# A change to a kernel

A Trainium2 kernel in Tile. Each change is traced through the code before it is run; then its result is given, and at the end why.

## The inputs

From the reference program:

~~~python
D_MODEL = 1024
BATCH = 1
SEQ = 256
DEPTH = 2
HEAD_DIM = 64
BLOCK = 128
A_Q_HEADS = 8
A_KV_HEADS = 2
A_WINDOW = 128
B_Q_HEADS = 8
B_KV_HEADS = 2
CMP_LEN = 32
CMP_STRIDE = 16
CMP_HIDDEN = 128
SLC_LEN = 64
N_SLC = 16
N_LOCAL_SLC = 2
B_WINDOW = 512
D_FF = 2816
CONV_WIDTH = 3
ROPE_THETA = 10000.0
EPS = 1e-6
TINY = 1e-30
A_WIDTH = A_Q_HEADS * HEAD_DIM
A_KV_WIDTH = A_KV_HEADS * HEAD_DIM
B_WIDTH = B_Q_HEADS * HEAD_DIM
B_KV_WIDTH = B_KV_HEADS * HEAD_DIM
N_NSA_GATES = 3 * B_Q_HEADS
IN_SIZES = (A_WIDTH, A_KV_WIDTH, A_KV_WIDTH,
            B_WIDTH, B_KV_WIDTH, B_KV_WIDTH, B_KV_WIDTH, B_KV_WIDTH, B_KV_WIDTH, B_KV_WIDTH,
            N_NSA_GATES, D_MODEL, D_MODEL)
IN_COLS = sum(IN_SIZES)
kernel_name = 'hybrid_swa_sink_nsa_convffn'
_drawn_inputs = setup_inputs
def setup_inputs(seed: int = 0) -> dict:
    key = jax.random.key(seed)
    ks = jax.random.split(key, 20)
    f32 = jnp.float32
    def nrm(k, shape, scale):
        return scale * jax.random.normal(k, shape, f32)
    x = nrm(ks[0], (BATCH, SEQ, D_MODEL), 1.0)
    positions = jnp.broadcast_to(jnp.arange(SEQ, dtype=jnp.int32)[None, :], (BATCH, SEQ))
    return {
        'x': x,
        'positions': positions,
        'attn_pre_gain': 1.0 + nrm(ks[1], (DEPTH, D_MODEL), 0.05),
        'attn_post_gain': 1.0 + nrm(ks[2], (DEPTH, D_MODEL), 0.05),
        'ffn_pre_gain': 1.0 + nrm(ks[3], (DEPTH, D_MODEL), 0.05),
        'ffn_post_gain': 1.0 + nrm(ks[4], (DEPTH, D_MODEL), 0.05),
        'w_in': nrm(ks[5], (DEPTH, D_MODEL, IN_COLS), D_MODEL ** -0.5),
        'attn_sinks': nrm(ks[6], (DEPTH, A_Q_HEADS), 1.0),
        'cmp_pos_emb': nrm(ks[7], (DEPTH, 2, CMP_LEN, HEAD_DIM), 0.1),
        'cmp_w1': nrm(ks[8], (DEPTH, 2, CMP_LEN * HEAD_DIM, CMP_HIDDEN), (CMP_LEN * HEAD_DIM) ** -0.5),
        'cmp_b1': nrm(ks[9], (DEPTH, 2, CMP_HIDDEN), 0.01),
        'cmp_w2': nrm(ks[10], (DEPTH, 2, CMP_HIDDEN, HEAD_DIM), CMP_HIDDEN ** -0.5),
        'w_branch_a': nrm(ks[11], (DEPTH, A_WIDTH, D_MODEL), A_WIDTH ** -0.5),
        'w_branch_b': nrm(ks[12], (DEPTH, B_WIDTH, D_MODEL), B_WIDTH ** -0.5),
        'w_out': nrm(ks[13], (DEPTH, D_MODEL, D_MODEL), D_MODEL ** -0.5),
        'ffn_w_up': nrm(ks[14], (DEPTH, D_MODEL, 2 * D_FF), D_MODEL ** -0.5),
        'ffn_conv_w': nrm(ks[15], (DEPTH, CONV_WIDTH, 2 * D_FF), CONV_WIDTH ** -0.5),
        'ffn_conv_b': nrm(ks[16], (DEPTH, 2 * D_FF), 0.01),
        'ffn_w_down': nrm(ks[17], (DEPTH, D_FF, D_MODEL), D_FF ** -0.5),
    }
def setup_inputs(seed=0):
    import zlib
    import numpy as np
    out = dict(_drawn_inputs(seed))
    spreads = {}
    factors = {'cmp_b1': 5.087, 'ffn_conv_b': 4.811}
    for name, (base, spread) in spreads.items():
        noise = np.random.default_rng([zlib.crc32(name.encode()), seed]).standard_normal(out[name].shape)
        drawn = base * np.exp(spread * noise) if base else spread * noise
        out[name] = __import__('jax').numpy.asarray(drawn.astype(out[name].dtype))
    for name, factor in factors.items():
        out[name] = (out[name] * factor).astype(out[name].dtype)
    return out
~~~

## The kernel

This version passes the check below. Parts that the changes do not touch are left out, as marked.

~~~python
import heapq
import math
from contextlib import ExitStack, nullcontext
import concourse.bass as bass
import concourse.tile as tile
from concourse import mybir
from concourse._compat import with_exitstack
F32 = mybir.dt.float32
F32R = mybir.dt.float32r
I32 = mybir.dt.int32
AF = mybir.ActivationFunctionType
ALU = mybir.AluOpType
AX = mybir.AxisListType
P = 128
T = 256
D = 1024
KD = D // P
DEPTH = 2
DFF = 2816
NJ = DFF // P
# ... lines 21 to 37 left out
def r32(ap):
    return ap.bitcast(F32)
IN_TILES = [(0, 512), (512, 512), (1536, 512), (2048, 280), (1024, 512), (2328, 384), (2712, 384), (3096, 512), (3608, 512)]
MANUAL = None
MANUAL0 = {mybir.EngineType.PE, mybir.EngineType.DVE, mybir.EngineType.Activation}
PLAN = {'A': (23, 24, 24, 34), 'B0': (39, 43), 'B1': (49, 53, 58, 64), 'C': 66, 'S': (56, 75)}
DL = {'qa0': 2, 'qa1': 13, 'ka': 6, 'qb0': 8, 'qr0': 8, 'qb1': 2, 'qr1': 4, 'cb0': 1, 'cb1': 3, 'ks': 1, 'kw': 6, 'pT': (3, 3, 2), 'pv': 4, 'hT': 1, 'ge': 3, 'pj': 4, 'cT': 5, 'cv': 9, 'yT': 1, 'h0': 5, 'h1': 4, 'uf': 0, 'x0': 3, 'x1': 3}
WARM = (6, 2, 3)
FIRST = [(0, 0), (1, 0), (0, 1), (1, 1), (0, 2), (1, 2), (0, 3), (1, 3)]
EARLY = {4: ("sg", 2), 6: ("sg", 2), 8: ("kB", 1)}
CMPI = (0, 0, 0, 0, 4, 6, 7, 8)
AH = (2, 2, 2, 3, 2, 2, 2, 2, 2)
TG = True
TE = False
UD = ()
OA = False
# ... lines 54 to 61 left out
):
    nc = tc.nc
    act, dve, pool, pe = nc.scalar, nc.vector, nc.gpsimd, nc.tensor
    cp = ctx.enter_context(tc.tile_pool(name="cp", bufs=1))
    wp = ctx.enter_context(tc.tile_pool(name="wp", bufs=4))
    ap_ = ctx.enter_context(tc.tile_pool(name="ap", bufs=1))
    sp = ctx.enter_context(tc.tile_pool(name="sp", bufs=4))
    ps = ctx.enter_context(tc.tile_pool(name="ps", bufs=2, space=bass.MemoryType.PSUM))
    if MANUAL:
        ctx.enter_context(tc.manual_schedule(engines=MANUAL))
# ... lines 72 to 75 left out
    def bank(tag):
        return ps.tile([P, 512], F32, tag=tag, name=nm(tag))
    def k4(dt=F32):
        return sp.tile([P, D], dt, tag="k4", bufs=3, name=nm("k4"))
# ... lines 80 to 83 left out
    def small(tag, w, bufs=4, dt=F32):
        return sp.tile([P, w], dt, tag=tag, bufs=bufs, name=nm(tag))
    def big8(tag, bufs):
        return ap_.tile([P, KD, T], F32R, tag=tag, bufs=bufs, name=nm(tag))
    def halves(ap):
        return [ap[:, 0:512], ap[:, 512:1024]]
    def copy(dst, src, scale=1.0):
        return act.activation(dst, src, AF.Copy, scale=scale)
    def sub(dst, a, b):
        return dve.tensor_tensor(dst, a, b, ALU.subtract)
# ... lines 94 to 98 left out
    def later(n, fn):
        at(clock[0] + n, fn)
# ... lines 101 to 103 left out
    def part(fn):
        fn()
        clock[0] += 1
        run_due()
# ... lines 108 to 111 left out
    class Stream:
        def __init__(self):
            self.specs, self.loaded, self.made, self.used, self.front = [], {}, {}, 0, 0
            self.room = {}
        def add(self, src, a, b, tag="w", ahead=2):
            self.specs.append((src, a, b, tag, ahead))
            return len(self.specs) - 1
        def load(self, i):
            src, a, b, tag, _ = self.specs[i]
            st = self.room.pop(i, None)
            if st is None:
                st = wp.tile([P, a, b], F32, tag="st", bufs=4, name=nm("st"))
            nc.sync.dma_start(st, src)
            self.loaded[i] = st, a, b, tag
        def early(self, i, tag, bufs):
            both = ap_.tile([P, 2, 2, 512], F32, tag=tag, bufs=bufs, name=nm("early"))
            self.room[i], self.room[i + 1] = both[:, 0], both[:, 1]
        def make(self, i=None):
            i = self.front if i is None else i
            if i < len(self.specs):
                self.high(i)()
        def high(self, i):
            if i not in self.loaded:
                self.load(i)
            st, a, b, tag = self.loaded.pop(i)
            both = None
            if tag == "w":
                hi = wp.tile([P, a, b], F32R, tag="wh", name=nm("wh"))
                lo = wp.tile([P, a, b], F32R, tag="wl", name=nm("wl"))
            elif tag in ("q8", "kB"):
                both = ap_.tile([P, 2, a, b], F32R, tag=tag, bufs=TAGS[tag], name=nm(tag))
                hi, lo = both[:, 0], both[:, 1]
            elif tag == "split":
                hi = ap_.tile([P, a, b], F32R, tag="kA", name=nm("kA"))
                lo = ap_.tile([P, a, b], F32R, tag="vbd", name=nm("vbd"))
            elif tag == "joint":
                both = wp.tile([P, a, 2, b], F32R, tag="wh", name=nm("wj"))
                hi, lo = both[:, :, 0], both[:, :, 1]
            else:
                hi = ap_.tile([P, a, b], F32R, tag=tag, bufs=TAGS[tag], name=nm(tag))
                lo = ap_.tile([P, a, b], F32R, tag=tag, bufs=TAGS[tag], name=nm(tag))
            copy(hi, st)
            def low():
                sub(lo, st, r32(hi))
                self.made[i] = (hi, lo, both)
                while self.front in self.made:
                    self.front += 1
            return low
        def next(self, a, b):
            while self.front < len(self.specs) and self.front <= self.used + self.specs[self.front][4]:
                self.make()
            assert self.specs[self.used][1:3] == (a, b), (self.used, self.specs[self.used][1:3], (a, b))
            self.used += 1
            return self.made[self.used - 1]
    TAGS = {"kB": 1, "sg": 2, "q8": 3}
    W = Stream()
    def stream_layer(l):
        off = 0
        jn = 0
        def joint(at_):
            nonlocal jn
            while jn < 8 and CMPI[jn] <= at_:
                W.add(cmp_w1[l, jn].rearrange("p (i h) -> p i h", i=4), 4, P, "joint")
                jn += 1
        for i, (c0, w) in enumerate(IN_TILES):
# ... lines 177 to 184 stand in the diff
        for wb in (w_branch_a, w_branch_b):
            v = wb[l].rearrange("(k p) n -> p k n", p=P)
            for n in range(2):
                for c in range(2):
# ... lines 189 to 199 stand in the diff
            if LAG <= j < NJ - 2:
                W.add(wd[:, j - LAG:j - LAG + 1, :], 1, D)
        for j in range(NJ - 4, NJ):
            early[l, j] = W.add(wd[:, j:j + 1, :], 1, D, {NJ - 1: "sg", NJ - 2: "kB"}.get(j, "w"))
    LAG = 2
    early = {}
    for l in range(DEPTH):
        stream_layer(l)
    X = cp.tile([P, 2, D], F32, name="X")
    xv = x[0].rearrange("(t p) d -> p t d", p=P)
    def gain_tile(which, l):
        g = ap_.tile([P, D], F32, tag="gain", bufs=2, name=nm("gain"))
# ... lines 212 to 221 left out
    for h in range(2):
        for t in range(2):
            act.dma_start(halves(X[:, t, :])[h], halves(xv[:, t, :])[h])
    for i in range(4):
        W.load(i)
    last_sq = [None]
    def table(fn):
        act.activation(small("warm", 1, 1), neg_half, fn)
    table(AF.Sin)
    def row_load(start, src):
        n = src.shape[0]
        i = 0
        while i < n:
            r = start + i
            c = min(n - i, P - r % P)
            nc.sync.dma_start(rows[r % P:r % P + c, r // P, :], src[i:i + c])
# ... lines 238 to 241 left out
    sink = cp.tile([P, DEPTH, 8], F32, name="sink")
    nc.sync.dma_start(sink, attn_sinks.partition_broadcast(P))
    for i, (tag, bufs) in EARLY.items():
        W.early(i, tag, bufs)
        W.load(i)
        W.load(i + 1)
# ... lines 248 to 257 left out
    nsink = cp.tile([P, DEPTH, 8], F32, name="nsink")
    vec = cp.tile([P, R_N], F32, name="vec")
    def load_vec(i0, i1):
        b = bank("T")
# ... lines 262 to 266 left out
    def cw(l, c, jj):
        o = R_CW + (l * 3 + c) * 44 + jj
        return vec[:, o:o + 1]
    def cb(l, jj):
        o = R_CB + l * 44 + jj
        return vec[:, o:o + 1]
    VT = [cp.tile([P, n * 64], F32R, name=f"VT{n}") for n in (17, 33)]
    for v in VT:
        pool.memset(r32(v), 0.0)
    tab = cp.tile([P, 4, 2, 64], F32, name="tab")
    def rope_tables():
        pf = small("r_pf", 2, 1)
# ... lines 279 to 281 left out
        for t in range(2):
            dve.tensor_scalar(r[:, t, :], freq, pf[:, t:t + 1], None, ALU.mult)
        dve.tensor_scalar(n, r, 1.0 / (2 * math.pi), MAGIC, ALU.mult, ALU.add)
# ... lines 285 to 288 left out
        for k in (c1, c2, c3):
            dve.scalar_tensor_tensor(r, n, -k, r, ALU.mult, ALU.add)
        dve.tensor_scalar(r, r, 3.1415925, -3.1415925, ALU.min, ALU.max)
        dve.scalar_tensor_tensor(n, r, -1.0, r, ALU.mult, ALU.max)
        dve.tensor_scalar(n, n, -1.0, math.pi / 2, ALU.mult, ALU.add)
        act.activation(s, r, AF.Sin)
        act.activation(c, n, AF.Sin)
        for i, f in ((0, -SCALE), (2, 1.0)):
            for h, g in ((0, -f), (1, f)):
                dd = slice(h * 32, h * 32 + 32)
                pool.tensor_scalar(tab[:, i, :, dd], c, f, None, ALU.mult)
                pool.tensor_scalar(tab[:, i + 1, :, dd], s, g, None, ALU.mult)
    def rstd_of(s2):
        r = small("rstd", 1, 8)
        pool.tensor_scalar(r, s2[:, 0:1], s2[:, 1:2], EPS, ALU.add, ALU.add)
        pool.tensor_tensor(r, r, neg_half, ALU.pow)
        return r
    def mean_sq(halves):
        s2 = small("s2", 2, 6)
        j = k4()
        for n, h in enumerate(halves):
            last_sq[0] = act.activation(j[:, n * 512:(n + 1) * 512], h, AF.Square, scale=1.0 / 32.0, accum_out=s2[:, n:n + 1])
        return s2
    def mm3(o, xh, xl, wh, wl, first, last):
        pe.matmul(o, xh, wh, start=first, stop=False, skip_group_check=True)
        pe.matmul(o, xh, wl, start=False, stop=False, skip_group_check=True)
        pe.matmul(o, xl, wh, start=False, stop=last, skip_group_check=True)
    def t4(src, dst_hi, dst_lo):
        b = bank("T")
        for k in range(4):
            pe.transpose(b[:, k * P:(k + 1) * P], src[:, k * P:(k + 1) * P], ident)
# ... lines 320 to 346 stand in the diff
    def first_T(t, h):
        b = bank("T")
        for k in range(4):
            pe.transpose(b[:, k * P:(k + 1) * P], X[:, t, (h * 4 + k) * P:(h * 4 + k + 1) * P], ident)
        m = k2().rearrange("p (k c) -> p k c", k=4)
        dve.tensor_tensor(m, b.rearrange("p (k c) -> p k c", k=4), gfirst[:, h * 4:h * 4 + 4, None].to_broadcast([P, 4, P]), ALU.mult)
        return m
    def first_split(t, h, m, pair):
        tk = slice(t * P, (t + 1) * P)
# ... lines 356 to 362 stand in the diff
        done = set()
        def products(t, c, bk, chs, w):
            todo = [(tt, p, k) for p in ((0, 0), (0, 1), (1, 0)) for tt in range(2) for k in range(2)] if c == 0 else \
                   [(t, p, k) for p in ((0, 0), (1, 0), (0, 1)) for k in range(2)]
            if c == 0:
                todo = todo[6 * t:6 * t + 6]
            for tt, (xp_, wp_), k in todo:
                tk = slice(tt * P, (tt + 1) * P)
                pe.matmul(bk[tt][:, :w], (xh, xl)[xp_][:, 2 * c + k, tk], chs[c][wp_][:, k, :],
                          start=(c == k == xp_ == wp_ == 0), stop=False, skip_group_check=True)
        def in_tile(i, tag, fin, tmajor=False, hooks={}):
            c0, w = IN_TILES[i]
            bk = [bank(tag) for _ in range(2)]
            chs = {}
            def go(t, c):
                if c not in chs:
                    chs[c] = W.next(2, w)
                ch = chs[c]
                tk = slice(t * P, (t + 1) * P)
                if first and i == 0 and c < 2:
                    products(t, c, bk, chs, w)
                    return
                for k in range(2):
                    kk = 2 * c + k
                    o, wh, wl = bk[t][:, :w], ch[0][:, k, :], ch[1][:, k, :]
                    if i == 2:
                        o = o.rearrange("p (y x d) -> p y x d", x=2, y=2)
                        wh, wl = [v.rearrange("p (x y d) -> p y x d", x=2, y=2) for v in (wh, wl)]
                    mm3(o, xh[:, kk, tk], xl[:, kk, tk], wh, wl, kk == 0, kk == 7)
                if c == 3:
# ... lines 393 to 400 stand in the diff
        rq = [None, None]
        last_exp = [None]
        def heads(b, c0, n):
            return b[:, c0:c0 + n * 64].rearrange("p (h d) -> p h d", h=n)
        def rope(src, t, q, h):
            cs, sn = (tab[:, 0, t], tab[:, 1, t]) if q else (tab[:, 2, t], tab[:, 3, t])
            d = k2()[:, 0:h * 64].rearrange("p (h d) -> p h d", h=h)
            e = k2()[:, 0:h * 64].rearrange("p (h d) -> p h d", h=h)
            dve.scalar_tensor_tensor(d, src, rs[t], cs[:, None, :].to_broadcast([P, h, 64]), ALU.mult, ALU.mult)
            for a, b in ((0, 32), (32, 0)):
                dve.scalar_tensor_tensor(e[:, :, a:a + 32], src[:, :, b:b + 32], rs[t],
                                         sn[:, None, a:a + 32].to_broadcast([P, h, 32]), ALU.mult, ALU.mult)
            dve.tensor_tensor(d, d, e, ALU.add)
            return d
        def stack_T(stk, dst, key, n):
            def fn():
                b = bank("T")
                for h in range(4):
                    pe.transpose(b[:, h * P:(h + 1) * P].bitcast(F32R), stk[:, h * P:(h + 1) * P], ident_r)
                copy(dst, b.rearrange("p (h c) -> p h c", h=4) if n == 0 else b.rearrange("p (g s c) -> p g s c", g=2, s=2))
                done.add(key)
            return fn
        def q_rot(qT, t, h0, src, key, delays, exp_after=None):
            d = rope(src, t, True, 4 * len(delays))
            for i, delay in enumerate(delays):
# ... lines 426 to 428 left out
                hi = copy(sv[:, :, 0, :], di)
                if exp_after is not None:
                    with tc.issue_after(hi.ins):
                        table(exp_after)
                    exp_after = None
                sub(sv[:, :, 1, :], di, r32(sv[:, :, 0, :]))
                h = h0 + 4 * i
                later(delay, stack_T(stk, qT[:, h:h + 4, t * P:(t + 1) * P], (key[0], t, h // 4), 0))
        def q_raw(qT, t, h0, src, key, delay):
            if rq[t] is None:
                rq[t] = small("rq", 1)
                pool.tensor_scalar(rq[t], rs[t], -SCALE, None, ALU.mult)
            stk = k2(F32R)
            sv = stk.rearrange("p (h a d) -> p h a d", h=4, a=2)
            copy(sv[:, :, 0, :], src, scale=rq[t])
            dve.scalar_tensor_tensor(sv[:, :, 1, :], src, rq[t], r32(sv[:, :, 0, :]), ALU.mult, ALU.subtract)
            later(delay, stack_T(stk, qT[:, h0:h0 + 4, t * P:(t + 1) * P], key, 0))
        def k_rot(t, src, dsts):
            d = rope(src, t, False, 2 * len(dsts))
            for i, (kT, key, delay) in enumerate(dsts):
# ... lines 449 to 451 left out
                copy(sv[:, :, 0], kb)
                sub(sv[:, :, 1], kb, r32(sv[:, :, 0]))
                later(delay, stack_T(stk, kT[:, :, :, t * P:(t + 1) * P], key, 1))
        def v_split(V, n, t, src, keys):
# ... lines 456 to 458 left out
            copy(vh, src, scale=rs[t])
            dve.scalar_tensor_tensor(vl, src, rs[t], r32(vh), ALU.mult, ALU.subtract)
            done.update(keys)
        qA, qB, qR = big8("q8", 3), big8("q8", 3), big8("q8", 3)
        kA = ap_.tile([P, 2, 2, T], F32R, tag="kA", name=nm("kA"))
        kB = ap_.tile([P, 2, 2, 2, T], F32R, tag="kB", name=nm("kB"))
        kS, kW = kB[:, 0], kB[:, 1]
        vA, vB = VT
        OB = [[None, None], [None, None]]
# ... lines 468 to 472 left out
        def fin_a(t, b):
# ... lines 474 to 479 left out
        def fin_c(t, b):
            q_rot(qB, t, 4, heads(b, 0, 4), ("qB", t, 1), (DL["qb1"],))
            q_raw(qR, t, 4, heads(b, 0, 4), ("qR", t, 1), DL["qr1"])
            for kd in range(2):
                kvd[t][kd] = k2()
                dv = kvd[t][kd][:, 0:256].rearrange("p (g a d) -> p g a d", g=2, a=2)
                src = heads(b, 256 + kd * 128, 2)
# ... lines 487 to 507 left out
        class Unit:
# ... lines 509 to 511 left out
            def scores(self):
                t, g, ns, nk = self.t, self.g, self.ns, self.nk
# ... lines 514 to 516 left out
                hp = 512 // w
                self.pt = (k4() if w > P else k2())[:, 0:4 * w].rearrange("p (h s c) -> p h s c", h=4, s=ns)
                self.mn, self.dn = small("mn", 4 * ns, 4), small("dn", 4 * ns, 4)
                for h0 in range(0, 4, hp):
# ... lines 521 to 527 left out
                    for h in range(hp):
                        for s in range(ns):
                            hh = h0 + h
# ... lines 531 to 537 left out
                            last_exp[0] = act.activation(self.pt[:, hh, s, :], sm[:, :nk], AF.Exp, bias=self.mn[:, i:i + 1],
                                           scale=-1.0, accum_out=self.dn[:, i:i + 1])
# ... lines 540 to 543 left out
            def probs_T(self):
                t, g, ns = self.t, self.g, self.ns
# ... lines 546 to 568 left out
            def values(self):
                t, g = self.t, self.g
                first = OB[self.br][g] is None
                if first:
                    OB[self.br][g] = bank("O")
                ov = OB[self.br][g].rearrange("p (k c) -> p k c", k=2)[:, :, t * P:(t + 1) * P]
                for s, kb, ph, pl in self.ph:
                    V = self.sets[s][1]
                    for par in range(2):
# ... lines 578 to 583 left out
                        first = False
# ... lines 585 to 666 left out
        def cmp_gelu(kd):
# ... lines 668 to 671 left out
            if kd == 0:
                hh = k1(F32R)[:, 0:64].rearrange("p (s c) -> p s c", s=2)
                copy(hh[:, 0], z3, scale=0.5)
                dve.scalar_tensor_tensor(hh[:, 1], z3, 0.5, r32(hh[:, 0]), ALU.mult, ALU.subtract)
            else:
                zv = z3.rearrange("p (g c) -> p g c", g=2)
                hh = k1(F32R).rearrange("p (s g r c) -> p s g r c", s=2, g=2, r=4)
# ... lines 679 to 709 left out
        def cmp_scores(t):
            kcs = cc["k"]
            assert all(("qR", t, i) in done for i in range(2))
            b = bank("S")
            for h in range(8):
                pe.matmul(b[:, h * 32:h * 32 + 32], qR[:, h, t * P:(t + 1) * P], kcs[:, h // 4].rearrange("p s c -> p (s c)"),
                          start=(h == 0), stop=True, skip_group_check=True)
# ... lines 717 to 720 left out
            dve.tensor_tensor(sm, bv[:, :, 0, :], mk[:, None, :].to_broadcast([P, 8, 16]), ALU.add)
            dve.tensor_tensor(sm, sm, bv[:, :, 1, :], ALU.add)
            mn, dn = small("cmn", 8, 2), small("cdn", 8, 2)
            dve.tensor_reduce(mn, sm, AX.X, ALU.min)
            dve.tensor_scalar(mn, mn, GUARD, None, ALU.min)
            dve.tensor_tensor(sm, mn[:, :, None].to_broadcast([P, 8, 16]), sm, ALU.subtract)
            last_exp[0] = act.activation(sm, sm, AF.Exp)
            dve.tensor_reduce(dn, sm, AX.X, ALU.add)
            dve.tensor_scalar(dn, dn, TINY, None, ALU.max)
            dve.tensor_tensor(dn, dn, GE[t][:, :, 0], ALU.mult)
            dve.reciprocal(dn, dn)
            dve.tensor_tensor(sm, sm, dn[:, :, None].to_broadcast([P, 8, 16]), ALU.mult)
        def cmp_probs_T():
            b = bank("T")
# ... lines 735 to 737 left out
            copy(ph, b[:, 0:256])
            sub(pl, b[:, 0:256], r32(ph))
# ... lines 740 to 755 left out
        for i, (s_, g) in enumerate(((sS, 0), (sS, 1), (sW, 0), (sW, 1))):
# ... lines 757 to 760 left out
        at(c + DL["cT"], cmp_probs_T)
        at(c + DL["cv"], cmp_values)
        for g in range(2):
            at(max(c + DL["cv"], e) + 1, lambda g=g: out_T(1, g))
        def sigmoids(n):
            with tc.issue_after(last_exp[0].ins):
                for t in range(2):
                    s = SG[t][:, n * D:(n + 1) * D]
                    act.activation(s, s, AF.Sigmoid)
        at(max(B(PLAN["S"][0]), B(max(PLAN["C"] + 1, PLAN["B1"][3])) + 1), lambda: sigmoids(0))
        at(max(B(PLAN["S"][1]), B(max(PLAN["C"] + 1, PLAN["B1"][3])) + 1), lambda: sigmoids(1))
        if first:
            with tc.manual_schedule(engines=MANUAL0):
# ... lines 774 to 780 stand in the diff
        cmp_w2_load(0)
        cmp_w2_load(1)
        in_tile(4, "mm", fin_c)
        in_tile(5, "mm", fin_gate(5))
        jn = [0]
        def joint(at_):
            while jn[0] < 8 and CMPI[jn[0]] <= at_:
                n = jn[0]
                jn[0] += 1
                if n % 4 == 3:
                    part(lambda: cmp_hidden(n))
                else:
                    cmp_hidden(n)
        in_tile(6, "mm", fin_gate(6), hooks={(t, c): [lambda p=2 * c + t: joint(p)] for t in range(2) for c in range(4)})
        joint(8)
        for i in range(7, 9):
            in_tile(i, "mm", fin_gate(i))
        gains["attn_post"] = gain_tile(attn_post_gain, l)
        yp = big8("x8", 2), big8("x8", 2)
        def branch(br):
            for n in range(2):
                ch = {}
                for t in range(2):
                    b = bank("mm" if n == 0 else "S")
                    def go(c):
                        if c not in ch:
                            ch[c] = W.next(2, 512)
                        for k in range(2):
                            kk = 2 * c + k
                            tk = slice(t * P, (t + 1) * P)
                            mm3(b, OT[br][:, kk, tk], OT[br][:, 4 + kk, tk], ch[c][0][:, k, :], ch[c][1][:, k, :], kk == 0, kk == 3)
                        if c == 1:
                            s = SG[t][:, br * D + n * 512:br * D + (n + 1) * 512]
                            dve.tensor_tensor(s, b, s, ALU.mult)
                            if br == 1:
                                ya = SG[t][:, n * 512:(n + 1) * 512]
                                dve.tensor_tensor(ya, ya, s, ALU.add)
                                tk = slice(t * P, (t + 1) * P)
                                later(DL["yT"], lambda: t4(ya, yp[0][:, n * 4:n * 4 + 4, tk], yp[1][:, n * 4:n * 4 + 4, tk]))
                    for c in range(2):
                        part(lambda: go(c))
# ... lines 822 to 831 stand in the diff
                ch[k] = W.next(1, D)
            w = ch[k]
# ... lines 834 to 862 stand in the diff
            gains["attn_pre"] = gain_tile(attn_pre_gain, l + 1)
        banks = {}
        def down_bank(t):
# ... lines 866 to 875 stand in the diff
        up_bank, up_w, gs, wdn = {}, {}, {}, {}
        def up(j, half, c0, c1):
            if j not in up_bank:
                up_bank[j] = bank("T" if j % 4 < 2 else "mm")
            if (j, half) not in up_w:
                up_w[j, half] = W.next(8, P)
            wh, wl, _ = up_w[j, half]
            o = up_bank[j][:, half * T + c0:half * T + c1]
            for k in range(8):
                pe.matmul(o, wh[:, k, :], hh[:, k, c0:c1], start=(k == 0), stop=False, skip_group_check=True)
                pe.matmul(o, wh[:, k, :], hl[:, k, c0:c1], start=False, stop=False, skip_group_check=True)
                pe.matmul(o, wl[:, k, :], hh[:, k, c0:c1], start=False, stop=(k == 7), skip_group_check=True)
        ga = {}
        def act_gate(j, half):
            if half == 0:
                ca = ga[j] = conv(up_bank[j], j, 0)
                act.activation(ca, ca, AF.Gelu_apprx_tanh)
                return
            ca = ga.pop(j)
            cv = conv(up_bank.pop(j), 22 + j, 1)
            dve.tensor_tensor(ca, ca, cv, ALU.mult)
            gh, gl = k1(F32R), k1(F32R)
            copy(gh, ca)
            sub(gl, ca, r32(gh))
            gs[j] = (gh, gl)
        def down(j, t, ns=(0, 1)):
            if j not in wdn:
                wdn[j] = W.next(1, D)
            wh, wl, _ = wdn[j]
            gh, gl = gs[j]
            bk = down_bank(t)
            tk = slice(t * P, (t + 1) * P)
            for n in ns:
                nn = slice(n * 512, (n + 1) * 512)
                mm3(bk[n], gh[:, tk], gl[:, tk], wh[:, 0, nn], wl[:, 0, nn], j == 0, j == NJ - 1)
        ub = {t: bank("mm") for t in range(2)}
        uw = {}
        def up_first(t, c):
# ... lines 914 to 931 stand in the diff
                    up_bank[j] = bank("T")
                for half in range(2):
                    pe.transpose(up_bank[j][:, half * T + t * P:half * T + (t + 1) * P],
                                 us[:, half * 256 + j * P:half * 256 + (j + 1) * P], ident)
            if t == 1:
                for j in range(2):
                    for half in range(2):
                        act_gate(j, half)
# ... lines 940 to 945 stand in the diff
            for half in range(2):
# ... lines 947 to 1002 stand in the diff
        row_load(R_CW, ffn_conv_w.rearrange("l c (j p) -> (l c j) p", p=P))
        row_load(R_CB, ffn_conv_b.rearrange("l (j p) -> (l j) p", p=P))
    gfirst = small("gfirst", KD, 1)
    def start():
        z = k2(F32R)
        dve.memset(r32(z), 0.0)
        zb = bank("S")
        def warm(n):
            for _ in range(n):
                pe.matmul(zb, z[:, 0:P], z, start=True, stop=True, skip_group_check=True)
        warm(WARM[0])
        gb = bank("T")
# ... lines 1015 to 1017 left out
        lw0 = W.high(0)
        low0 = first_split(0, 0, m0, xp)
        warm(WARM[1])
        low1 = first_split(1, 0, first_T(1, 0), xp)
# ... lines 1022 to 1025 left out
        W.make(1)
        def second():
            m0, m1 = first_T(0, 1), first_T(1, 1)
            lw = W.high(2)
            lows = [first_split(t, 1, m, xp) for t, m in ((0, m0), (1, m1))]
            lw()
            for f in lows:
                f()
        def rest():
            for t in range(2):
                rs[t] = rstd_of(mean_sq(halves(X[:, t, :])))
            dve.tensor_scalar(nsink, sink, -1.0, None, ALU.mult)
            rope_tables()
            table(AF.Exp)
        steps = {2: [second], 4: [lambda: W.make(3)], 5: [rest]}
        return {FIRST[i]: fns for i, fns in steps.items()}
# ... lines 1042 to 1051 stand in the diff
        'w_branch_a', 'w_branch_b', 'w_out', 'ffn_w_up', 'ffn_conv_w', 'ffn_conv_b', 'ffn_w_down']
_OUTS = [((1, 256, 1024), 'float32')]
def _constants():
    import numpy as np
    c = np.zeros((P, C_W), np.float32)
    c[:, C_ID:C_ID + P] = np.eye(P, dtype=np.float32)
    q = np.arange(P)[:, None]
    k = np.arange(P)[None, :]
    causal = np.where(k > q, BIG, 0.0)
    c[:, C_CAUSAL + P:C_CAUSAL + 256] = causal
    c[:, C_BAND:C_BAND + P] = np.where(k > q, 0.0, BIG)
# ... lines 1063 to 1070 left out
def _layout_w_in(w):
    import numpy as np
    w = np.asarray(w).reshape(DEPTH, 4, 2, P, -1)
    return np.concatenate([w[..., c0:c0 + n].transpose(0, 1, 3, 2, 4).reshape(DEPTH, -1) for c0, n in IN_TILES], axis=1)
def _layout_cmp_w1(w):
    import numpy as np
    return np.asarray(w).reshape(DEPTH, 8, 4, P, P).transpose(0, 1, 3, 2, 4).reshape(DEPTH, 8, P, 4 * P)
def _layout_ffn_w_up(w):
    import numpy as np
    w = np.asarray(w).reshape(DEPTH, KD, P, 2, NJ, P)
    first = w[:, :, :, :, :2].reshape(DEPTH, 4, 2, P, 512).transpose(0, 1, 3, 2, 4).reshape(DEPTH, 4, P, D)
    rest = w[:, :, :, :, 2:].transpose(0, 4, 3, 2, 1, 5).reshape(DEPTH, 2 * NJ - 4, P, D)
    return np.concatenate([first, rest], axis=1)
_LAYOUTS = {"w_in": _layout_w_in, "cmp_w1": _layout_cmp_w1, "ffn_w_up": _layout_ffn_w_up}
# ... lines 1085 to 1088 left out
def kernel(**inputs):
# ... lines 1090 to 1096 left out
    for name in _INS + ["consts"]:
        a = _np.ascontiguousarray(_array(name, inputs))
        arrays[f"in_{name}_dram"] = a
        args.append(nc.dram_tensor(f"in_{name}_dram", a.shape, _mybir.dt.from_np(a.dtype), kind="ExternalInput").ap())
    for i, (shape, dtype) in enumerate(_OUTS):
        dt = _mybir.dt.from_np(_np.dtype(dtype))
        args.append(nc.dram_tensor(f"out_{i}_dram", shape, dt, kind="ExternalOutput").ap())
# ... lines 1104 to 1108 left out
~~~

## The check

Each version is built for the chip and then run in the instruction-level simulator with its race detector on. The run must end, and the outputs must be finite and agree with the reference within bounds. A version can fail by a data race, a semaphore race, a deadlock, NaN or inf, wrong values, a read of memory that it has not written, or a refusal by the build. The simulator fills memory that was never written with NaN and refuses most reads of bytes that still belong to an earlier tile. Tile gives a tile its slot at its first write; tiles of one tag take their slots in the order in which the code first writes them, while other ready work may be reordered; a deadlock over slots is found when the kernel is built.

## Change 1, to the kernel above

~~~diff
--- before.py
+++ after.py
@@ -177,8 +177,11 @@
             for c in range(4):
                 if i == 6:
                     joint(2 * c)
-                W.add(w_in[l, off:off + 2 * P * w].rearrange("(p k n) -> p k n", p=P, k=2), 2, w,
-                      ahead=0 if i == 1 and c < 2 or i == 0 else AH[i])
+                at_home = {0: "q8", 1: "split"}.get(c, "w") if i == 0 and l else "w"
+                n = W.add(w_in[l, off:off + 2 * P * w].rearrange("(p k n) -> p k n", p=P, k=2), 2, w, at_home,
+                          ahead=0 if i == 1 and c < 2 or i == 0 else AH[i])
+                if i == 0:
+                    early[l, "in", c] = n
                 off += 2 * P * w
             if i == 6:
                 joint(8)
@@ -189,11 +192,11 @@
                     W.add(v[:, 2 * c:2 * c + 2, n * 512:(n + 1) * 512], 2, 512)
         wo = w_out[l].rearrange("(k p) n -> p k n", p=P)
         for k in range(8):
-            W.add(wo[:, k:k + 1, :], 1, D, {2: "kB", 5: "split", 6: "sg", 7: "sg"}.get(k, "w"))
+            W.add(wo[:, k:k + 1, :], 1, D, {2: "kB", 5: "split", 6: "sg", 7: "q8"}.get(k, "w"), ahead=2 if k < 3 else 0)
         wd = ffn_w_down[l].rearrange("(j p) n -> p j n", p=P)
         wu = ffn_w_up[l]
         for c in range(4):
-            W.add(wu[c].rearrange("p (k n) -> p k n", k=2), 2, 512, "q8" if c == 0 else "w", ahead=0)
+            W.add(wu[c].rearrange("p (k n) -> p k n", k=2), 2, 512, "kB" if c == 0 else "w", ahead=0)
         for j in range(2, NJ):
             for half in range(2):
                 W.add(wu[2 * j + half].rearrange("p (k n) -> p k n", k=8), 8, P, ahead=0 if j < 3 else 2)
@@ -320,27 +323,25 @@
         bv = b.rearrange("p (k c) -> p k c", k=4)
         copy(dst_hi, bv)
         sub(dst_lo, bv, r32(dst_hi))
-    def t8(src, pair, t):
-        tk = slice(t * P, (t + 1) * P)
-        for h in range(2):
-            t4(src[:, h * 512:(h + 1) * 512], pair[0][:, h * 4:h * 4 + 4, tk], pair[1][:, h * 4:h * 4 + 4, tk])
-    def behind(ins):
-        return nullcontext() if ins is None else tc.issue_after(ins.ins)
-    def post_norm(t, banks, gain, follow=None, after=None):
-        s2 = mean_sq(banks)
+    def norm_a(banks, gain):
+        s2 = small("s2", 2, 6)
+        j = k4()
         g = [k2(), k2()]
-        with behind(after):
-            for n in range(2):
-                dve.tensor_tensor(g[n], banks[n], gain[:, n * 512:(n + 1) * 512], ALU.mult)
-        r = rstd_of(s2)
-        last = None
         for n in range(2):
-            xs = X[:, t, n * 512:(n + 1) * 512]
-            with behind(last):
-                dve.scalar_tensor_tensor(xs, g[n], r, xs, ALU.mult, ALU.add)
-            if follow:
-                last = follow(n)
-        return last
+            c = slice(n * 512, (n + 1) * 512)
+            act.activation(j[:, c], banks[n], AF.Square, scale=1.0 / 32.0, accum_out=s2[:, n:n + 1])
+            dve.tensor_tensor(g[n], banks[n], gain[:, c], ALU.mult)
+        return g, rstd_of(s2)
+    def norm_b(t, n, g, r):
+        xs = X[:, t, n * 512:(n + 1) * 512]
+        dve.scalar_tensor_tensor(xs, g[n], r, xs, ALU.mult, ALU.add)
+    def post_norm(t, banks, gain, follow):
+        g, r = norm_a(banks, gain)
+        for n in range(2):
+            norm_b(t, n, g, r)
+            follow(n)
+    def t4_of(src, pair, t, h):
+        t4(src[:, h * 512:(h + 1) * 512], pair[0][:, h * 4:h * 4 + 4, t * P:(t + 1) * P], pair[1][:, h * 4:h * 4 + 4, t * P:(t + 1) * P])
     def gained(xg, t, gain, n):
         c = slice(n * 512, (n + 1) * 512)
         return dve.tensor_tensor(xg[:, c], X[:, t, c], gain[n], ALU.mult)
@@ -356,7 +357,7 @@
         ho = pair[0][:, h * 4:h * 4 + 4, tk]
         copy(ho, m)
         return lambda: sub(pair[1][:, h * 4:h * 4 + 4, tk], m, r32(ho))
-    def attn_layer(l, xp, rs, gains, first):
+    def attn_layer(l, xp, rs, gains, first, order, last_T):
         xh, xl = xp
         base = clock[0]
         SG = [ap_.tile([P, QKV], F32, tag="sg", bufs=2, name=nm("SG")) for _ in range(2)]
@@ -393,8 +394,8 @@
                     fin(t, bk[t])
                 if tmajor and t == 1 and c < 2:
                     W.make()
-            order = FIRST if first and i == 0 else [(t, c) for t in range(2) for c in range(4)] if tmajor else [(t, c) for c in range(4) for t in range(2)]
-            for t, c in order:
+            todo = FIRST if first and i == 0 else [(t, c) for t in range(2) for c in range(4)] if tmajor else [(t, c) for c in range(4) for t in range(2)]
+            for t, c in todo:
                 for fn in hooks.get((t, c), ()):
                     fn()
                 part(lambda: go(t, c))
@@ -774,7 +775,7 @@
                 hooks = start()
                 in_tile(0, "mm", fin_a, hooks=hooks)
         else:
-            in_tile(0, "mm", fin_a, tmajor=True)
+            in_tile(0, "mm", fin_a, tmajor=True, hooks={(0, 3): [last_T[0]], (1, 0): [last_T[1]], (1, 1): [order.close]})
         in_tile(1, "S", fin_b)
         in_tile(2, "mm", fin_d)
         in_tile(3, "mm", fin_gate(3))
@@ -822,10 +823,9 @@
         branch(0)
         branch(1)
         return yp
-    def out_layer(l, yp, gains):
+    def out_layer(l, yp, gains, order):
         gains["ffn_pre"] = gain_tile(ffn_pre_gain, l)
         res = [[bank("O"), bank("O")], [bank("S"), bank("S")]]
-        hp = big8("q8", 3), big8("q8", 3)
         ch = {}
         def go(t, k):
             if k not in ch:
@@ -834,29 +834,57 @@
             tk = slice(t * P, (t + 1) * P)
             for n in range(2):
                 nn = slice(n * 512, (n + 1) * 512)
-                mm3(res[t][n], yp[0][:, k, tk], yp[1][:, k, tk], w[0][:, 0, nn], w[1][:, 0, nn], k == 0, k == 7)
-            if k == 7:
-                after(t)
-        def after(t):
-            gf = gains["ffn_pre"]
-            post_norm(t, res[t], gains["attn_post"])
-            xg = k4()
-            s2 = mean_sq(halves(X[:, t, :]))
-            if TG and t == 1:
-                with tc.issue_after(last_sq[0].ins):
-                    table(AF.Gelu_apprx_tanh)
-            r = rstd_of(s2)
+                mm3(res[t][n], yp[0][:, k, tk], yp[1][:, k, tk], w[0][:, 0, nn], w[1][:, 0, nn],
+                    k == seq[t][0], k == seq[t][-1])
+        def product(t, ks):
+            for k in ks:
+                part(lambda: go(t, k))
+        def scaled(t, r):
             for n in range(2):
                 c = slice(n * 512, (n + 1) * 512)
-                dve.scalar_tensor_tensor(xg[:, c], X[:, t, c], r, gf[:, c], ALU.mult, ALU.mult)
-            later(DL["h0"] if t == 0 else DL["h1"], lambda: t8(xg, hp, t))
-        for t in range(2):
-            for k in range(8):
-                part(lambda: go(t, k))
-                if t == 1 and k in (0, 2, 5, 7):
-                    W.make()
-        return hp
-    def ffn_layer(l, hp, gains, last):
+                dve.scalar_tensor_tensor(xg[t][:, c], X[:, t, c], r, gf[:, c], ALU.mult, ALU.mult)
+        seq = list(range(8)), [2, 0, 1, 3, 4, 5, 6, 7]
+        gf, gp = gains["ffn_pre"], gains["attn_post"]
+        xg = {}
+        first = W.used
+        product(0, [0])
+        order.enter_context(tc.manual_schedule(engines=MANUAL0))
+        for k in range(1, 8):
+            if k < 6:
+                W.make(first + k + 2)
+            product(0, [k])
+        hp = big8("q8", 3), big8("q8", 3)
+        g, r = norm_a(res[0], gp)
+        product(1, seq[1][:1])
+        low = W.high(first + 8)
+        for n in range(2):
+            norm_b(0, n, g, r)
+        r = rstd_of(mean_sq(halves(X[:, 0, :])))
+        low()
+        xg[0] = k4()
+        low = W.high(first + 9)
+        scaled(0, r)
+        low()
+        product(1, seq[1][1:5])
+        t4_of(xg[0], hp, 0, 0)
+        product(1, seq[1][5:6])
+        t4_of(xg[0], hp, 0, 1)
+        W.make(first + 10)
+        W.make(first + 11)
+        product(1, seq[1][6:])
+        g, r = norm_a(res[1], gp)
+        low = W.high(first + 12)
+        for n in range(2):
+            norm_b(1, n, g, r)
+        low()
+        s2 = mean_sq(halves(X[:, 1, :]))
+        if TG:
+            table(AF.Gelu_apprx_tanh)
+        r = rstd_of(s2)
+        xg[1] = k4()
+        scaled(1, r)
+        return hp, [lambda: t4_of(xg[1], hp, 1, 0), lambda: t4_of(xg[1], hp, 1, 1)]
+    def ffn_layer(l, hp, gains, last, order, last_T):
         hh, hl = hp
         gains["ffn_post"] = gain_tile(ffn_post_gain, l)
         if not last:
@@ -866,10 +894,13 @@
             if t not in banks:
                 banks[t] = [bank("S" if t == 0 else "O") for _ in range(2)]
             return banks[t]
-        def conv(b, jj, half):
+        lows = []
+        def conv(b, jj, half, then=None):
             c = k1()
             u = b[:, half * T:(half + 1) * T]
             act.activation(c, u, AF.Identity, bias=cb(l, jj), scale=cw(l, 2, jj))
+            if then:
+                then()
             dve.scalar_tensor_tensor(c[:, 1:T], u[:, 0:T - 1], cw(l, 1, jj), c[:, 1:T], ALU.mult, ALU.add)
             dve.scalar_tensor_tensor(c[:, 2:T], u[:, 0:T - 2], cw(l, 0, jj), c[:, 2:T], ALU.mult, ALU.add)
             return c
@@ -914,18 +945,20 @@
             if c not in uw:
                 uw[c] = W.next(2, 512)
             tk = slice(t * P, (t + 1) * P)
-            for k in range(2):
-                kk = 2 * c + k
-                mm3(ub[t], hh[:, kk, tk], hl[:, kk, tk], uw[c][0][:, k, :], uw[c][1][:, k, :], kk == 0, kk == 7)
+            for a, b in ((0, 0), (0, 1), (1, 0)):
+                for k in range(2):
+                    kk = 2 * c + k
+                    pe.matmul(ub[t], hp[a][:, kk, tk], uw[c][b][:, k, :], start=(kk == a == b == 0), stop=(kk == 7 and a == 1), skip_group_check=True)
             if c == 3:
                 us = k2()
                 if t in UD:
                     dve.tensor_copy(us, ub[t])
                 else:
                     copy(us, ub[t])
-                later(DL["uf"] + t, lambda: up_first_T(t, us))
-            if t == 1:
-                W.make()
+                if t == 0:
+                    for fn in last_T:
+                        fn()
+                later(2 if t == 0 else 1, lambda: up_first_T(t, us))
         def up_first_T(t, us):
             for j in range(2):
                 if j not in up_bank:
@@ -940,6 +973,8 @@
         for t in range(2):
             for c in range(4):
                 part(lambda: up_first(t, c))
+                if (t, c) == (1, 0):
+                    order.close()
         for j in range(2, NJ - 1):
             for half in range(2):
                 part(lambda: up(j, half, 0, T))
@@ -947,56 +982,62 @@
                 act_gate(j, half)
             if j in (NJ - 8, NJ - 6):
                 W.make(early[l, NJ - 1 if j == NJ - 6 else NJ - 2])
+            if not last and j in (NJ - 7, NJ - 5):
+                W.make(early[l + 1, "in", 1 if j == NJ - 5 else 0])
             if j < NJ - 2:
                 for t in range(2):
                     part(lambda: down(j - LAG, t))
         j = NJ - 1
+        order.enter_context(tc.manual_schedule(engines=MANUAL0))
         part(lambda: up(j, 0, 0, T))
-        ca = conv(up_bank[j], j, 0)
+        ca = conv(up_bank.pop(j), j, 0)
+        act.activation(ca, ca, AF.Gelu_apprx_tanh)
+        up_bank[j] = bank("mm")
         part(lambda: up(j, 1, 0, T))
-        cv = conv(up_bank.pop(j), 22 + j, 1)
-        act.activation(ca, ca, AF.Gelu_apprx_tanh)
+        nxt = None if last else [early[l + 1, "in", c] for c in range(4)]
+        cv = conv(up_bank.pop(j), 22 + j, 1, None if last else lambda: lows.append(W.high(nxt[2])))
         dve.tensor_tensor(ca, ca, cv, ALU.mult)
         gh, gl = k1(F32R), k1(F32R)
-        ends = copy(gh, ca), sub(gl, ca, r32(gh))
+        copy(gh, ca)
+        sub(gl, ca, r32(gh))
         gs[j] = (gh, gl)
-        def make_behind():
-            with tc.issue_after(ends[0].ins), tc.issue_after(ends[1].ins):
-                W.make()
-        order = [(j, t) for t in range(2) for j in range(NJ - 4, NJ)]
         rs = [None, None]
-        order_ = [None]
-        xp = None if last else (big8("x8", 2), big8("x8", 2))
-        def after(t):
-            if last:
+        js = range(NJ - 4, NJ)
+        def downs(t, js, ns=(0, 1)):
+            for j in js:
+                part(lambda: down(j, t, ns))
+        if last:
+            def after(t):
                 ov = out[0].rearrange("(t p) d -> p t d", p=P)[:, t, :]
-                post_norm(t, banks[t], gains["ffn_post"], lambda n: nc.sync.dma_start(halves(ov)[n], halves(X[:, t, :])[n]) and None)
-                return
-            xg = k4()
-            order_[0] = post_norm(t, banks[t], gains["ffn_post"], lambda n: gained(xg, t, halves(gains["attn_pre"]), n), order_[0] if OA else None)
+                post_norm(t, banks[t], gains["ffn_post"], lambda n: nc.sync.dma_start(halves(ov)[n], halves(X[:, t, :])[n]))
+            order.close()
+            downs(0, js)
+            after(0)
+            downs(1, js[:2])
+            for n in range(2):
+                downs(1, js[2:], (n,))
+            after(1)
+            return None, rs, []
+        lows.append(W.high(nxt[3]))
+        for f in lows:
+            f()
+        xp = big8("x8", 2), big8("x8", 2)
+        xg = [None, None]
+        def update(t, g, r):
+            xg[t] = k4()
+            for n in range(2):
+                norm_b(t, n, g, r)
+                gained(xg[t], t, halves(gains["attn_pre"]), n)
             rs[t] = rstd_of(mean_sq(halves(X[:, t, :])))
-            if TE and t == 1:
-                with tc.issue_after(last_sq[0].ins):
-                    table(AF.Exp)
-            later(DL["x0"] if t == 0 else DL["x1"], lambda: t8(xg, xp, t))
-        if last:
-            for j, t in order[:6]:
-                part(lambda: down(j, t))
-                if (j, t) == (NJ - 1, 0):
-                    after(t)
-            rest = order[6:]
-            for n in range(2):
-                for j, t in rest:
-                    part(lambda: down(j, t, (n,)))
-            after(1)
-            return xp, rs
-        for i, (j, t) in enumerate(order):
-            part(lambda: down(j, t))
-            if j == NJ - 1:
-                after(t)
-            if i in (1, 2, 5, 7):
-                make_behind()
-        return xp, rs
+        downs(0, js)
+        update(0, *norm_a(banks[0], gains["ffn_post"]))
+        downs(1, js[:3])
+        t4_of(xg[0], xp, 0, 0)
+        downs(1, js[3:])
+        g, r = norm_a(banks[1], gains["ffn_post"])
+        t4_of(xg[0], xp, 0, 1)
+        update(1, g, r)
+        return xp, rs, [lambda: t4_of(xg[1], xp, 1, 0), lambda: t4_of(xg[1], xp, 1, 1)]
     rs = [None, None]
     xp = big8("x8", 2), big8("x8", 2)
     def more_rows():
@@ -1042,10 +1083,12 @@
     more_rows()
     later(20, lambda: load_vec(0, 4))
     gains = {}
+    order = ExitStack()
+    last_T = []
     for l in range(DEPTH):
-        yp = attn_layer(l, xp, rs, gains, l == 0)
-        hp = out_layer(l, yp, gains)
-        xp, rs = ffn_layer(l, hp, gains, l == DEPTH - 1)
+        yp = attn_layer(l, xp, rs, gains, l == 0, order, last_T)
+        hp, last_T = out_layer(l, yp, gains, order)
+        xp, rs, last_T = ffn_layer(l, hp, gains, l == DEPTH - 1, order, last_T)
     idle(50)
 _INS = ['x', 'positions', 'attn_pre_gain', 'attn_post_gain', 'ffn_pre_gain', 'ffn_post_gain',
         'w_in', 'attn_sinks', 'cmp_pos_emb', 'cmp_w1', 'cmp_b1', 'cmp_w2',
~~~

### Trace

1. The diff in order.
 - `stream_layer`: layer 1's tile 0 chunks 0 and 1 get tags `q8` and `split`, and the indices go in `early[l, "in", c]`. `wo` 7 goes from `sg` to `q8`, `wo` 3..7 get `ahead=0`, and `wu[0]` goes from `q8` to `kB`.
 - `t8`, `behind` and the old `post_norm` give way to `norm_a`, `norm_b`, `post_norm` and `t4_of` (tags `s2`, `k4`, `k2`, `rstd`, `T`).
 - `attn_layer`: new arguments, local `order` renamed `todo`, three hooks in tile 0.
 - `out_layer`: hand-written order under `manual_schedule`; `res[1]` starts with k=2; the last transposes are returned.
 - `ffn_layer`: `conv(..., then)`, a new product order in `up_first`, the manual region closed after (1, 0), early makes at j=15 and 17, an `mm` bank for the second half of j=21, a new tail.
 - Main loop: one `ExitStack` and `last_T` passed along.

2. Names. `t8` and `behind` have no remaining printed caller. `early` is filled for both layers before any make, because `stream_layer` runs for each `l` first. `ExitStack.close()` leaves the stack empty and usable again, so the regions run: enter in `out_layer`, close after `up_first(1, 0)`, enter at j=21, close before the last layer's `downs(0, js)` or at hook (1, 1) of the next layer. Inside `in_tile` the local is now `todo`; `order.close` is looked up in the body of `attn_layer`, where `order` is the argument. Every close has its enter.

3. Does the stream return weights in order? Let f be the index of `wo` 0. At the first `next`, `ahead=2` makes f..f+2. The loop makes f+3 at k=1, f+4 at k=2, up to f+7 at k=5, each before its product. `front` is then f+8 with `ahead=0`, and 8 <= 7 fails, so nothing extra is made. f+8..f+12 are made by hand. In `up_first`, `front` is f+13, also `ahead=0`, so the four calls return f+8..f+11 with shape (2, 512). The order holds.

4. Can a `w` slot wait close a cycle under program order? Tag `wh` has 4 slots. The `w` sequence is b6, b7, wo0, wo1, wo3, wo4, wu1, wu2, wu3, up(2,0). `wo3` needs b6 and `wo4` needs b7, both finished in `branch(1)`. `W.high(first + 9)` is wu1 and needs wo0, whose last reader is `product(1, seq[1][1:5])` = k 0, 1, 3, 4, printed after it. So ACT waits here for a PE instruction that stands later in the text. PE reaches it after `product(1, [2])`, with operands `yp` and wo0 ready and `res[1]` in `S` banks free since `branch`; it needs nothing from that ACT copy or from DVE after it. `scaled(0, r)` needs Squares issued before the copy. No cycle. wu2 needs wo1, wu3 needs wo3, up(2,0) needs wo4; all are read in that same product, before their makes.

5. The other tags in `out_layer`. `wo5` takes `kA` and `vbd`, as it did before; `wo6` takes both `sg` slots once `branch(1)` and its one-step transposes are through. `q8` has three slots: `wo7` takes one after attention, the two `hp` tiles take the others. `wu0` in `kB` is [P,2,2,512], 8 KiB, equal to the attention `kB`; it needs wo2, whose last reader is `product(1, seq[1][:1])`, just above. The moved k=2 explains itself there, and nothing is stranded.

6. Accumulation in `res[1]`. Flags are `k == seq[t][0]` and `k == seq[t][-1]`: k=2 starts, k=7 stops, and every k occurs once. By the Trainium skill's PSUM page, the start clears the written bits of the whole bank; each `res` tile is its own bank, so no other group is harmed. In `up_first`, `kk == a == b == 0` holds only on the first of the 24 matmuls, and the stop comes at kk=7, a=1, the last one.

7. The norms. `norm_a` squares the two banks into `s2[:, 0:1]` and `s2[:, 1:2]`, and `rstd_of` adds both. `norm_b` adds `g*r` into X, and `mean_sq` reads X afterwards. `k4` has 3 slots: scratch, scratch, xg0, scratch, scratch, xg1. On strict rotation xg1 wants the slot of xg0, whose four-block transposes for both halves were issued earlier. At the layer end the list is scratch, xg0, scratch, scratch, xg1, scratch; `t4_of(xg[0], xp, 0, 1)` stands before `update(1, ...)`, so xg0 is drained first here too.

8. Is `hh` for t=1 written before its reader? `last_T` runs inside `up_first(0, 3)`; (1, 0) comes after it. The two `T` banks it uses are freed by ACT copies and DVE subs. `up_first_T(0)` with delay 2 runs after (1, 0) and takes `T` for j=0 and 1. `up_first_T(1)` has delay 1 and runs after (1, 3). Both halves of `us` are present before `act_gate`. This closes.

9. The early makes. At j=15 `in0` takes the `q8` slot `wo7` left; live are two `hp` plus `in0`, three. At j=17 `in1` takes `kA` and `vbd`, left by `wo5`. `wd` 20 in `kB` (j=14) needs wu0, read last at `up_first(1, 0)`. `wd` 21 in `sg` needs wo6, read in `product(1)`. All are past. In the next layer qA and qB can use the `hp` slots, finished with up(21), and qR waits for `in0`, read last at (1, 0) of tile 0. `kA` waits for `in1`, read last at (1, 1).

10. The tail at j=21. `next` for up(21,0) also makes wd18 (slot of up(20,0)), and for up(21,1) wd19 (slot of up(20,1)). `in2` in `conv` needs up(21,0), `in3` needs up(21,1); both matmuls stand earlier. After the lows, `front` reaches tile 1 c0 at wd18+8 with `ahead=0`, so the `down` calls return wd18..wd21. Could the split bank be misread? `up_bank.pop(j)` gives half 0 from `T`; half 1 goes to columns 256:512 of a fresh `mm` bank, started at k=0, and `conv(..., 1)` reads those columns. The `mm` slot comes from j=18, whose gates are done.

11. Crossing into layer 1 under the manual order. PE runs tile 0 t=0 with `xp` blocks of token tile 0, which both `t4_of(xg[0], ...)` calls wrote. Hook (0, 3) writes kk 0..3 for t=1 and hook (1, 0) kk 4..7, ahead of `go(1, 0)`. `fin_a(0)` uses `rs[0]`, set in `update(0)`. `W.make()` at (1, 0) and (1, 1) takes the slots of wd18 and wd19, both drained by `downs(1, ...)`. Does the table load in `q_rot` contradict the order? It follows `hi` in the text, so its edge agrees.

12. Last layer: the region closes first, `downs(1, js[:2])` covers 18 and 19, then 20 and 21 run per half, each product once, and `post_norm` stores each half after `norm_b` wrote it. `k2`, `k1` and the end of `gain_tile` are in left-out lines; their use counts do not visibly grow.

13. Weighing. No replacement tile exceeds its tag's size, so space does not move. The riskiest access is the wu1 write by `W.high(first + 9)` into wo0's slot ahead of its last reader in the text; the independent PE line `product(1, seq[1][1:5])` closes it. No fault was found, so the forecast is a pass, with the remaining risk in the builder's handling of manual regions.

Verdict before the run: it passes the check (chance of passing: 83 in 100).

### Result

The version passed the check. It also gave the right result on a Trainium2 chip.

## Why change 1 passed

A near version deadlocked:

~~~text
DeadlockException: Deadlock detected!
Tile wh_643_2578 (needed by I-2580, InstActivation from kernel.py::91) is waiting for a slot of tag 'wh' of pool 'wp' (bufs=4); all of that tag's slots are held by wh_599_2335, wh_604_2387, wh_607_2393, wh_615_2422.
Tile T_630_2485 (needed by I-2486, InstMatmult from kernel.py::322) is waiting for a slot of tag 'T' of pool 'ps' (bufs=2); all of that tag's slots are held by T_628_2479, T_629_2482.
Tile st_663_2655 (needed by I-2656, InstDMACopy from kernel.py::124) is waiting for a slot of tag 'st' of pool 'wp' (bufs=4); all of that tag's slots are held by st_642_2576, st_645_2582, st_648_2588, st_655_2632.
[cut]
~~~

From that version to this one:

~~~diff
--- before.py
+++ after.py
@@ -957,9 +957,7 @@
                     copy(us, ub[t])
                 if t == 0:
-                    last_T[0]()
-                    up_first_T(0, us)
-                    last_T[1]()
-                else:
-                    later(DL["uf"] + t, lambda: up_first_T(t, us))
+                    for fn in last_T:
+                        fn()
+                later(2 if t == 0 else 1, lambda: up_first_T(t, us))
         def up_first_T(t, us):
             for j in range(2):
~~~

Rule, from code and message: tag `T` has two slots, and a tile keeps its slot until its last reader.

Easiest place to break: the handoff of tag `T` in `up_first`. `up_first_T` takes both banks for `up_bank[0]` and `up_bank[1]`. They stay held until `act_gate`, which needs the t=1 transposes, hence `up_first(1, c)`. That needs `hh`/`hl` of token tile 1, written by both `last_T` functions, each with its own `T` bank in `t4`.

The passing code runs `for fn in last_T: fn()` first, and `later(2 if t == 0 else 1, ...)` puts `up_first_T(0, us)` after part (1, 0). Each `t4` bank is freed by its `copy` and `sub`, then the pair is taken.

The near version calls `last_T[0]()`, `up_first_T(0, us)`, `last_T[1]()`. The message has T_630 waiting for a matmult of the transpose in `t4`, with both slots held by T_628 and T_629. By the code order of the first writes of tag `T`, T_630 is the second function's bank and T_628 and T_629 are the two `up_bank` tiles; the message itself does not name these roles. The cycle closes: T_630 needs a gate that needs T_630's data. The `wh` and `st` waits are likely knock-on. The near version was refused at build, so it never ran on a chip.

The trace in hindsight. Step 8 decided it: it puts both `last_T` calls before `up_first_T(0)` takes `T`. It did not say that the pair stays held until `act_gate`, and step 13 ranked the `wo0` slot as riskiest instead. One false step: step 3, "At the first `next`, `ahead=2` makes f..f+2". By the end of the last `next` call in `branch`, which starts with used = f-1, f and f+1 were already made, so the first `next` of `out_layer` makes f+2 only; the returned order is unchanged. Step 12 rested on left-out lines for `k1`, `k2` and the end of `gain_tile`. The pass settles its doubts about the manual regions and slot waits for this order.

To carry over. When a change moves transposes that share a two-slot PSUM tag with long-lived banks, list the tag's first writes in code order and check that no later tile of the tag feeds the work that frees the held pair.
